# Transformer layer with two attention branches, adaptive norm and gated convolutional FFN

A Trainium2 kernel in Tile, and a series of changes to it. Each change is traced through the code, then its result is given.

The kernel runs one layer over 1024 prompt tokens and 32 sample tokens, in stages called in order by `run`. Most products split both operands into a high and a low F32R part, and `mm3` adds three TensorE matmuls into one PSUM bank. Most raw weights stream through "wr" tiles of pool `W`, and `wsplit` turns most of these into "wh" and "wl" with ScalarE and VectorE. In `stage_merge` the output projection is summed in groups of chunks by `nat`; in `stage_up` the generator `up` computes each gate chunk from seven block products, with `up(0)` and `up(1)` interleaved at their `yield`. Semaphores are derived from tile accesses, and a tile waits for a free slot of its tag, which its holder gives up after its last reader.

## The inputs

The reference program's inputs, by name, type and shape:

~~~text
x_prompt: float32 [1, 1024, 1024]
x_sample: float32 [1, 32, 1024]
cache_mla_ckv: float32 [1, 1, 512, 256]
cache_mla_krope: float32 [1, 1, 512, 32]
cache_sb_k: float32 [1, 1, 512, 8, 64]
cache_sb_v: float32 [1, 1, 512, 8, 64]
state_ffn_conv: float32 [1, 1, 2, 5632]
c_prompt: float32 [1, 1024]
c_sample: float32 [1, 1024]
w_ada: float32 [1, 1024, 6144]
b_ada: float32 [1, 6144]
g_pre_mix: float32 [1, 1024]
g_post_mix: float32 [1, 1024]
g_pre_ffn: float32 [1, 1024]
g_post_ffn: float32 [1, 1024]
w_in: float32 [1, 1024, 4256]
g_q_lat: float32 [1, 384]
w_uq: float32 [1, 384, 768]
g_kv_lat: float32 [1, 256]
w_uk: float32 [1, 256, 512]
w_uv: float32 [1, 256, 512]
w_proj_a: float32 [1, 512, 1024]
w_proj_b: float32 [1, 512, 1024]
w_out: float32 [1, 1024, 1024]
w_up: float32 [1, 1024, 5632]
conv_w: float32 [1, 3, 5632]
conv_b: float32 [1, 5632]
w_down: float32 [1, 2816, 1024]
~~~

## The kernel

This version passes the check below. Parts that the changes do not touch are left out, as marked.

~~~python
import numpy as np
from contextlib import ExitStack
import concourse.bass as bass
import concourse.tile as tile
from concourse import mybir
F32 = mybir.dt.float32
F32R = mybir.dt.float32r
BF16 = mybir.dt.bfloat16
AF = mybir.ActivationFunctionType
ALU = mybir.AluOpType
AX = mybir.AxisListType
PSUM = bass.MemoryType.PSUM
DRAM = bass.MemoryType.DRAM
P = 128
D = 1024
KT = 8
TP = 1024
TS = 32
T = TP + TS
NB = 352
PAST = 512
KS = PAST + TS
NH = 8
FF = 2816
NCH = FF // P
EPS = 1e-6
NEG = -1e30
N_IN = 4256
BIG = 1056
NK = 2
UW = 1060
YW = 1058
HC = 528
UT = 1060
class K:
    def __init__(self, tc, a, ctx):
        self.tc, self.nc, self.a, self.ctx = tc, tc.nc, a, ctx
        self.n = 0
        self.in_w = []
    def nm(self, s):
        self.n += 1
        return f"{s}_{self.n}"
    BUFS = {"A": 5, "Q": 3, "big": 3, "o": 2, "QZ": 1, "t": 5, "mh": 3, "ml": 3, "ada": 1, "G": 1, "Gs": 1, "xs": 1, "jk": 1, "s": 3, "pv": 1, "tr": 2, "mm": 2, "KSm": 1, "VSm": 1, "ObH": 1, "ObL": 1}
    def tl(self, pool, shape, dt=F32, tag=None):
        return pool.tile(shape, dt, tag=tag, name=self.nm(tag or "t"), bufs=self.BUFS.get(tag))
    def bank(self, tag):
        return self.tl(self.ps, [P, 512], F32, tag)
    def hi(self, out, in_, scale=1.0):
        self.nc.scalar.activation(out, in_, AF.Identity, scale=scale)
    def lo(self, out, full, hi):
        self.nc.vector.tensor_tensor(out, full, hi.bitcast(F32), ALU.subtract)
    def mm3(self, ps, lh, ll, rh, rl, start, stop):
        m = self.nc.tensor.matmul
        m(ps, lh, rh, start=start, stop=False)
        m(ps, lh, rl, start=False, stop=False)
        m(ps, ll, rh, start=False, stop=stop)
    def wload(self, parts):
        nc = self.nc
        raw = self.tl(self.W, [P, 1024], F32, "wr")
        for c0, n, src, k in parts:
            nc.sync.dma_start(raw[:, c0 : c0 + n].rearrange("p (k c) -> p k c", k=k), src)
        return raw
    def wsplit(self, raw, n=1024):
        h = self.tl(self.W, [P, 1024], F32R, "wh")
        l = self.tl(self.W, [P, 1024], F32R, "wl")
        self.hi(h[:, :n], raw[:, :n])
        self.lo(l[:, :n], raw[:, :n], h[:, :n])
        return h, l
    def rstd(self, ss, n, rows):
        nc = self.nc
        v = self.tl(self.sm, [P, 1], F32, "rv")
        r = self.tl(self.sm, [P, 1], F32, "rs")
        nc.gpsimd.tensor_scalar(v[:rows], ss[:rows], 1.0 / n, EPS, ALU.mult, ALU.add)
        nc.gpsimd.tensor_tensor(r[:rows], v[:rows], self.mhalf[:rows], ALU.pow)
        return r
    def sumsq(self, src, rows, pool, tag, width=1024):
        junk = self.tl(pool, [P, width], F32, tag)
        junk = (junk.bitcast(BF16) if width == 512 else junk)[:, : src.shape[-1]]
        ss = self.tl(self.sm, [P, 1], F32, "ss")
        self.nc.scalar.activation(junk[:rows], src, AF.Square, accum_out=ss[:rows])
        return ss
    def consts(self):
        nc, a = self.nc, self.a
        nc.scalar.preload_act_table_set("natural_log_exp_and_others")
        c = self.cp = self.ctx.enter_context(self.tc.tile_pool(name="const", bufs=1))
        self.sm = self.ctx.enter_context(self.tc.tile_pool(name="small", bufs=4))
        self.ps = self.ctx.enter_context(self.tc.tile_pool(name="ps", bufs=2, space=PSUM))
        self.dr = self.ctx.enter_context(self.tc.tile_pool(name="scratch", bufs=1, space=DRAM))
        self.W = self.ctx.enter_context(self.tc.tile_pool(name="w", bufs=2))
        def ct(shape, dt=F32, name="c"):
            return c.tile(shape, dt, name=self.nm(name))
# ... lines 92 to 113 left out
    def rows_T(self, ps, v, srcs, dma):
        for r0, n, x in srcs:
            dma(v[r0 : r0 + n], x.rearrange("(k p) -> k p", p=P))
        n = v.shape[0]
        self.nc.tensor.transpose(ps[:, :n], v, self.idt[:n, :n])
        return ps[:, :n]
# ... lines 120 to 130 left out
    def ada_prep(self, tp):
# ... lines 132 to 147 left out
        self.cT = self.cp.tile([P, 8, 32], F32, name="cT")
        nc.vector.memset(self.cT, 0.0)
        nc.vector.tensor_copy(self.cT[:, :, 0:2], ps[:, 0:16].rearrange("p (j k) -> p k j", j=2))
        self.gtd = self.dr.tile([2, 2, D], F32, name="gtd")
# ... lines 152 to 182 left out
    def gain(self, out, v, g0, k0=0, n=8):
        k = slice(k0, k0 + n)
        self.nc.vector.scalar_tensor_tensor(
            out[:, k], self.adaT[:, v, k], 1.0, self.gvT[:, g0 + k0 : g0 + k0 + n].unsqueeze(2).broadcast_to([P, n, 2]),
            ALU.add, ALU.mult)
# ... lines 188 to 240 left out
    def quarters(self, dst, src, eng=None):
        for j in range(4):
            c = slice(j * 256, j * 256 + 256)
            if eng is None:
                self.nc.sync.dma_start(dst[32 * j : 32 * j + 32], src[:, c])
            else:
                eng.dma_start(dst[:, c], src[32 * j : 32 * j + 32])
    def rstd_s(self, f, tp):
        nc = self.nc
        junk = self.tl(tp, [P, 512], F32, "hf")[:, :256]
        ss = self.tl(self.sm, [P, 1], F32, "ss")
        nc.scalar.activation(junk, f, AF.Square, accum_out=ss)
        ps = self.bank("tr")
        nc.tensor.matmul(ps[:, 0:1], self.sel, ss, start=True, stop=True)
        tot = self.tl(self.sm, [P, 1], F32, "tot")
        nc.vector.tensor_copy(tot, ps[:, 0:1])
        return self.rstd(tot, D, P)
    def new_H(self):
        self.Hp = self.tc.alloc_tile_pool(name=self.nm("H"), bufs=1, side="right", reuse_waits="tile")
        self.Hht = self.Hp.tile([P, KT, T], F32R, name=self.nm("hh"))
        self.Hlt = self.Hp.tile([P, KT, T], F32R, name=self.nm("hl"))
        self.Hh = [self.Hht[:, k] for k in range(KT)]
        self.Hl = [self.Hlt[:, k] for k in range(KT)]
    def stage_h(self):
# ... lines 265 to 267 left out
        with self.tc.tile_pool(name="st_h", bufs=2, reuse_waits="tile") as tp, self.tc.tile_pool(name="wada", bufs=8, reuse_waits="tile") as wp:
            self.ada_prep(tp)
            xts = []
            def load(t):
                x = self.tl(wp, [P, D], F32, "x")
                nc.sync.dma_start(x, a["x_prompt"][0, t * P : (t + 1) * P])
                nc.vector.tensor_scalar(x, x, self.rstd(self.sumsq(x, P, tp, "jk0", 1024), D, P), None, ALU.mult)
                xts.append(x)
            def norm(t, hf):
                self.norm_T(t, xts[t : t + 4] if t < 8 else [xs], self.g1, 0, tp, 4 * hf, 4 * hf + 4)
# ... lines 278 to 297 left out
    def mtile(self, wh, wl, xh, xl, blocks, nk, tags="mm"):
        tags = tags.split()
        for i, (c0, n) in enumerate(blocks):
            ps = self.bank(tags[i % len(tags)])
            for k in range(nk):
                self.mm3(ps[:, :n], wh[:, k], wl[:, k], xh[k][:, c0 : c0 + n], xl[k][:, c0 : c0 + n],
                         k == 0, k == nk - 1)
            yield c0, n, ps
    BLK = ((0, NB), (NB, NB), (2 * NB, NB))
    def w_in_tile(self, c0):
        if self.in_w:
            return self.in_w.pop(0)
        raw = self.wload([(0, 1024, self.a["w_in"][0, :, c0 : c0 + P].rearrange("(k p) c -> p k c", p=P), 8)])
        h, l = self.wsplit(raw)
        v = lambda t: t.rearrange("p (k c) -> p k c", k=8)
        return v(h), v(l)
    def to_natural(self, f, outs, ev):
        nc = self.nc
        for t0 in (0, 4, 8):
            tr = self.bank("tr")
            n = 4 if t0 < 8 else 1
            for j in range(n):
                r = P if t0 < 8 else TS
                nc.tensor.transpose(tr[:r, j * P : j * P + P], f[:, (t0 + j) * P : (t0 + j) * P + r], self.idt)
            ev(tr, t0, n, P if t0 < 8 else TS)
    def sb_pair(self, p):
# ... lines 324 to 367 left out
        V = self.tl(self.Sp, [P, 8, 2, P], F32R, "V")
# ... lines 369 to 372 left out
        def vsplit(st, tr, t0, n, r):
            if t0 < 8:
                sv = st.rearrange("r (j h d) -> r j h d", j=4, h=2)
                nc.vector.tensor_copy(V[:, t0 : t0 + 4, :, 0:64], sv)
                nc.vector.tensor_tensor(V[:, t0 : t0 + 4, :, 64:128], sv,
                                        V[:, t0 : t0 + 4, :, 0:64].bitcast(F32), ALU.subtract)
            else:
                nc.gpsimd.tensor_copy(self.vsb[:, p * P : p * P + P], st[:r, :P])
        self.to_natural(vf, None, ev_out("v", vsplit))
        def score(h, ps, i, c0, n, last):
            q = slice(i * P, (i + 1) * P)
            Q, KH, KL = (Qe, KHe, KLe) if h == 0 else (Qo, KHo, KLo)
            nc.tensor.matmul(ps[:, :n], Q[:, q], KH[:, c0 : c0 + n], start=True, stop=False)
            if last:
                d = i * P - c0
                nc.tensor.matmul(ps[:, d : d + P], self.idb, self.msk[:, 0:P], start=False, stop=False)
            nc.tensor.matmul(ps[:, :n], Q[:, q], KL[:, c0 : c0 + n], start=False, stop=True)
# ... lines 390 to 393 left out
    def sb_weights(self, pieces, w):
        nc = self.nc
        A = self.tl(self.At, [P, TP], F32, "A")
# ... lines 397 to 409 left out
    def mla_weights(self, pieces, w):
        nc = self.nc
        B = self.tl(self.At, [P, TP], F32, "A")
# ... lines 413 to 476 left out
    def ptrans_sample(self, B):
        nc = self.nc
        PT = self.tl(self.At, [P, TP], F32, "A")
        tr = self.bank("tr")
        for j in range(4):
            nc.tensor.transpose(tr[:, j * P : j * P + P], B[:, j * P : j * P + P], self.idt)
        nc.scalar.copy(PT[:, 0:512], tr)
        tr = self.bank("tr")
        nc.tensor.transpose(tr[:TS, :P], B[:, 512:544], self.idt)
        nc.scalar.copy(PT[:TS, 512:640], tr[:TS, :P])
        return PT
# ... lines 488 to 498 left out
    def sb_sample(self, b):
        nc, a = self.nc, self.a
        os = self.osb
        QZ = self.tl(self.sm2, [P, 4, 64], F32, "QZ")
# ... lines 503 to 532 left out
        B = self.sb_weights(pieces, KS)
        PT = self.ptrans_sample(B)
        def vals(kt, pp):
            if kt < 4:
                return cv[:, kt * 256 + pp * P : kt * 256 + pp * P + P]
            return self.vsb[:, (2 * b + pp) * P : (2 * b + pp + 1) * P]
# ... lines 539 to 542 left out
    def gates(self, ms):
        nc = self.nc
        for m in ms:
            wh, wl = self.w_in_tile(2208 + m * P)
            if self.ada_todo:
                self.ada_step(2, self.W, self.At)
            for c0, n, ps in self.mtile(wh, wl, self.Hh, self.Hl, self.BLK, KT):
                g = self.tl(self.At, [P, 512], F32, "nat")
                nc.vector.tensor_copy(g[:, :n], ps[:, :n])
                nc.gpsimd.dma_start(self.gd[m, :, c0 : c0 + n], g[:, :n])
    def att_pools(self):
        nc = self.nc
        self.sm2 = self.At = self.tc.alloc_tile_pool(name="att", bufs=2, reuse_waits="tile")
# ... lines 556 to 558 left out
        for i in range(1):
            h = self.At.tile([P, 512], F32R, name=self.nm("ptd"), bufs=1)
            l = self.At.tile([P, 512], F32R, name=self.nm("ptd"), bufs=1)
# ... lines 562 to 565 left out
        self.qt = self.At.tile([P, T], F32, name="qt", bufs=1)
        nc.sync.dma_start(self.qt, self.a["k_ropeq"])
        self.obd, self.oad = ([self.dr.tile([P, T], F32, name=f"{n}{k}") for k in range(4)] for n in ("ob", "oa"))
        self.gd = self.dr.tile([16, P, T], F32, name="gd")
        self.pbd = self.dr.tile([8, P, T], F32, name="pbd")
        self.x1d = self.dr.tile([8, P, D], F32, name="x1d")
        self.x1s = self.dr.tile([P, 256], F32, name="x1s")
    def stage_sb(self):
        nc = self.nc
        S = self.Sp = self.tc.alloc_tile_pool(name="sb", bufs=2, reuse_waits="tile")
        self.qsb = S.tile([P, 4, TS], F32, name="qsb", bufs=1)
        self.ksb = S.tile([P, 4, TS], F32, name="ksb", bufs=1)
        self.vsb = S.tile([TS, 512], F32, name="vsb", bufs=1)
        self.osb = S.tile([P, 4, TS], F32, name="osb", bufs=1)
        self.KLz = [S.tile([P, TP], F32R, name=self.nm("KLz"), bufs=1) for _ in range(2)]
# ... lines 581 to 611 left out
    def stage_lat(self):
        nc, a = self.nc, self.a
        L = self.Lp = self.tc.alloc_tile_pool(name="lat", bufs=1, reuse_waits="tile")
        t1 = lambda w, dt=F32R: L.tile([P, w], dt, name=self.nm("lat"))
# ... lines 616 to 622 left out
        self.QZm = L.tile([P, 4, 64], F32, name="QZm")
        self.QRm = L.tile([P, 8, TS], F32, name="QRm")
        lp = self.tc.alloc_tile_pool(name="lt", bufs=2, reuse_waits="tile")
        def latent(m0, n, pool, tag):
            f = []
            for m in range(m0, m0 + n):
                x = self.tl(pool, [P, T], F32, tag)
                f.append(x)
                wh, wl = self.w_in_tile(m * P)
                for c0, n_, ps in self.mtile(wh, wl, self.Hh, self.Hl, self.BLK, KT):
                    nc.scalar.copy(x[:, c0 : c0 + n_], ps[:, :n_])
            return f
# ... lines 635 to 663 left out
        KR = self.KR
# ... lines 665 to 704 left out
    def stage_mla(self):
        nc, a = self.nc, self.a
        M = self.tc.alloc_tile_pool(name="mla", bufs=2, side="right", reuse_waits="tile")
        qt = self.qt
        QZ, QR = self.QZm, self.QRm
        nc.vector.memset(QZ, 0.0)
        KHs = [M.tile([P, TP], F32R, name=self.nm("KH"), bufs=1) for _ in range(NK)]
        KLs = [M.tile([P, TP], F32R, name=self.nm("KL"), bufs=1) for _ in range(NK)]
# ... lines 713 to 716 left out
        for p in range(4):
# ... lines 718 to 732 left out
            QH, QL = [], []
            KH, KL = ([x[(2 * p + e) % NK] for e in range(2)] for x in (KHs, KLs))
# ... lines 735 to 752 left out
            if p % 2 == 0:
                hf = p // 2
                raw = self.wload([(0, 512, a["w_uv"][0, :, hf * 256 : hf * 256 + 256]
                                   .rearrange("(k p) c -> p k c", p=P), 2)])
                h, l = self.wsplit(raw, 512)
# ... lines 758 to 769 left out
            def score(e, ps, i, c0, n, last):
                q, c = slice(i * P, (i + 1) * P), slice(c0, c0 + n)
                m = nc.tensor.matmul
                m(ps[:, :n], QH[e][:, q], KH[e][:, c], start=True, stop=False)
                m(ps[:, :n], QH[e][:, q], KL[e][:, c], start=False, stop=False)
                if last:
                    d = i * P - c0 + 64
                    m(ps[:, d : d + 64], self.idb, self.mk64, start=False, stop=False)
                m(ps[:, :n], QL[e][:, q], KH[e][:, c], start=False, stop=True)
            if p % 2:
                self.mla_sample(p // 2, M, QZ, QR)
# ... lines 781 to 786 left out
    def mla_sample_keys(self, M):
        nc, a = self.nc, self.a
        CSh, CSl = ([t[:, k, :] for k in range(2)] for t in
                    (self.tl(M, [P, 2, KS], F32R, g) for g in ("ObH", "ObL")))
        cc = self.tl(self.At, [P, TP], F32, "A")
        nc.sync.dma_start(cc.rearrange("p (t c) -> p t c", t=4),
                          a["cache_mla_ckv"][0, 0].rearrange("(t p) c -> p t c", p=P))
        for k in range(2):
            tr = self.bank("tr")
            for t in range(4):
                nc.tensor.transpose(tr[:, t * P : t * P + P], cc[:, t * 256 + k * P : t * 256 + k * P + P], self.idt)
            self.hi(CSh[k][:, :PAST], tr)
            self.lo(CSl[k][:, :PAST], tr, CSh[k][:, :PAST])
# ... lines 800 to 803 left out
    def mla_sample(self, b, M, QZ, QR):
        nc, a = self.nc, self.a
        CSh, CSl = self.mla_sample_keys(M)
        if b == 0:
            self.osm = self.sm2.tile([P, 4, TS], F32, name=self.nm("os"), tag="os", bufs=1)
        KSm = self.tl(M, [P, 2, KS], F32, "KSm")
        VSm = self.tl(M, [P, 5, 256], F32, "VSm")
        bc = slice(b * 256, b * 256 + 256)
        raw = self.wload([(0, 512, a["w_uk"][0, :, bc].rearrange("(k p) c -> p k c", p=P), 2),
                          (512, 512, a["w_uv"][0, :, bc].rearrange("(k p) c -> p k c", p=P), 2)])
        h, l = (x.rearrange("p (s k c) -> p s k c", s=2, k=2) for x in self.wsplit(raw))
# ... lines 815 to 826 left out
        for j in range(2):
            c = slice(j * 272, j * 272 + 272)
            ps = self.tl(self.ps, [P, 512], F32, "s")
            nc.tensor.matmul(ps[:, :272], QR[64:128, 4 * b : 4 * b + 4].rearrange("p h q -> p (h q)"),
                             self.KR[64:128, c], start=True, stop=False, skip_group_check=True)
            for pp in range(2):
                nc.tensor.matmul(ps[64 * pp : 64 * pp + 64, :272], QZ[:, 2 * b + pp], KSm[:, pp, c],
                                 start=False, stop=True, skip_group_check=True)
            pieces.append((ps, j * 272, 272))
        PT = self.ptrans_sample(self.mla_weights(pieces, KS))
        def vals(kt, pp):
            r = P if kt < 4 else TS
            return VSm[:r, kt, pp * P : pp * P + P]
# ... lines 840 to 843 left out
    def proj_b(self, i, M):
        nc, a = self.nc, self.a
        NQ = T // 4
# ... lines 847 to 849 left out
        for k in range(4):
            f = self.tl(self.At, [P, 512], F32, "nat")[:, :NQ]
            nc.sync.dma_start(f, self.obd[k][:, c0 : c0 + NQ])
            self.hi(oh[:, k], f)
            self.lo(ol[:, k], f, oh[:, k])
        for m in range(KT):
            raw = self.wload([(0, 512, a["w_proj_b"][0, :, m * P : m * P + P].rearrange("(k p) c -> p k c", p=P), 4)])
            h, l = (x[:, :512].rearrange("p (k c) -> p k c", k=4) for x in self.wsplit(raw, 512))
            for _, n, ps in self.mtile(h, l, [oh[:, k] for k in range(4)], [ol[:, k] for k in range(4)], ((0, NQ),), 4):
                g = self.tl(self.At, [P, 512], F32, "nat")
                nc.scalar.copy(g[:, :n], ps[:, :n])
                nc.gpsimd.dma_start(self.pbd[m, :, c0 : c0 + n], g[:, :n])
    def natural(self, facc, lhs, ws, first, done=None, tags="s"):
        nc = self.nc
        n = 0
        self.added = [None, None]
        for t in range(8):
            tk = slice(t * P, t * P + P)
            for h in range(2):
                hs = slice(h * 512, h * 512 + 512)
                ps = self.bank(tags.split()[n % len(tags.split())])
                n += 1
                for i, ((lh, ll), (wh, wl)) in enumerate(zip(lhs, ws)):
                    self.mm3(ps, lh[:, tk], ll[:, tk], wh[:, hs], wl[:, hs], i == 0, i == len(lhs) - 1)
                if first:
                    nc.scalar.copy(facc[t][:, hs], ps)
                else:
                    self.added[h] = nc.vector.tensor_tensor(facc[t][:, hs], facc[t][:, hs], ps, ALU.add).ins
            if done:
                done(t)
    def natural_s(self, facc, lhs, ws, first, done=None):
        nc = self.nc
        ps = self.bank("pv")
        mm = [(x, w) for x, wl in zip(lhs, ws) for w in wl]
        for i, (x, w) in enumerate(mm):
            for j in range(4):
# ... lines 886 to 889 left out
        else:
            nc.vector.tensor_tensor(facc[8], facc[8], ps[:, :256], ALU.add)
        if done:
            done(8)
    def new_facc(self, pool):
        return [pool.tile([P, D] if t < 8 else [P, 256], F32, name=self.nm("facc")) for t in range(9)]
    def dsplit(self, pool, raw, tags="dh dl"):
        h, l = (self.tl(pool, [P, D], F32R, g) for g in tags.split())
        self.hi(h, raw)
        self.lo(l, raw, h)
        return h, l
    def gate_rows(self, i, gname, G, Gs, tmp, tmps):
        nc, g = self.nc, self.a[gname][0]
        nc.sync.dma_start(G, self.gtd[i, 0].partition_broadcast(P))
        nc.sync.dma_start(tmp, g.partition_broadcast(P))
        nc.vector.tensor_tensor(G, G, tmp, ALU.mult)
        for j in range(4):
            r, c = slice(32 * j, 32 * j + 32), slice(256 * j, 256 * j + 256)
            nc.sync.dma_start(Gs[r], self.gtd[i, 1, c].partition_broadcast(32))
            nc.sync.dma_start(tmps[r], g[c].partition_broadcast(32))
        nc.vector.tensor_tensor(Gs, Gs, tmps, ALU.mult)
    def post(self, f, rs, G, x, eng=None):
        nc = self.nc
        nc.vector.scalar_tensor_tensor(f, f, rs, G, ALU.mult, ALU.mult)
        (eng or nc.vector).tensor_tensor(f, f, x, ALU.add)
    def stage_merge(self):
        nc, a = self.nc, self.a
        E = self.E = self.tc.alloc_tile_pool(name="acc", bufs=1, reuse_waits="tile")
        facc = self.facc = self.new_facc(E)
        E3 = self.E3 = self.tc.alloc_tile_pool(name="work", bufs=2, reuse_waits="tile")
        O = self.tc.alloc_tile_pool(name="mrgo", bufs=1, side="right", reuse_waits="tile")
        m0 = [self.tl(E3, [P, T], F32R, g) for g in ("mh", "ml")]
        xo = {n: O.tile([P, T], F32R, name=self.nm("o" + n)) for n in "h0 h3 l3 l2 l0 h1 l1 h2".split()}
        xh, xl = ([xo[f"{c}{k}"] for k in range(4)] for c in "hl")
        for k in range(4):
            f = self.tl(E3, [P, UW], F32, "t")[:, :T]
            nc.sync.dma_start(f, self.oad[k])
            self.hi(xh[k], f)
            self.lo(xl[k], f, xh[k])
        lhs, lhs_s, ws = [], [], []
        def nat(n, first=False, done=None):
            b = lambda x: x.bitcast(F32)
            self.natural_s(facc, lhs_s[:n], [(b(h), b(l)) for h, l in ws[:n]], first, done)
            self.natural(facc, lhs[:n], ws[:n], first, done)
            del lhs[:n], lhs_s[:n], ws[:n]
        for m in range(KT):
            mc = slice(m * P, (m + 1) * P)
            raw = self.wload([(0, 512, a["w_proj_a"][0, :, mc].rearrange("(k p) c -> p k c", p=P), 4)])
            h, l = (x[:, :512].rearrange("p (k c) -> p k c", k=4) for x in self.wsplit(raw, 512))
            gs = []
            for s in (0, 1):
                g = self.tl(E3, [P, UW], F32, "t")[:, :T]
                nc.sync.dma_start(g, self.gd[8 * s + m])
                nc.scalar.activation(g, g, AF.Sigmoid)
                gs.append(g)
            mh, ml = m0 if m == 0 else [self.tl(E3, [P, T], F32R, g) for g in ("mh", "ml")]
            ga, gb = gs
            pb = self.tl(E3, [P, UW], F32, "t")[:, :T]
            nc.sync.dma_start(pb, self.pbd[m])
            nc.vector.tensor_tensor(gb, gb, pb, ALU.mult)
            for c0, n, ps in self.mtile(h, l, xh, xl, self.BLK, 4, "mm tr"):
                c = slice(c0, c0 + n)
                nc.vector.tensor_tensor(ga[:, c], ps[:, :n], ga[:, c], ALU.mult)
            nc.vector.tensor_tensor(ga, ga, gb, ALU.add)
            self.hi(mh, ga)
            self.lo(ml, ga, mh)
            ms = self.tl(E3, [P, TS], F32, "gs")
            nc.vector.tensor_copy(ms, ga[:, TP:T])
            lhs.append((mh, ml))
            lhs_s.append(ms)
            raw = self.tl(self.W, [P, D], F32, "wr")
            nc.sync.dma_start(raw, a["w_out"][0, mc])
            ws.append(self.dsplit(E3, raw, "dh dl" if m % 3 < 2 else "dr dr"))
            if m in (2, 4, 6):
                nat(2 if m < 6 else 1, m == 2)
        O.release()
        H = self.Hp = self.tc.alloc_tile_pool(name="h2", bufs=1, side="right", reuse_waits="tile")
        self.B1h, self.B1l, self.B2h, self.B2l = (H.tile([P, 4, HC], F32R, name=self.nm("B")) for _ in range(4))
        Fp = self.Fp = self.tc.alloc_tile_pool(name="h2f", bufs=1, side="right", reuse_waits="tile")
        self.f2 = Fp.tile([P, KT, HC], F32, name="f2")
        G = self.tl(E3, [P, UW], F32, "t")[:, :D]
        tmp = self.tl(E3, [P, UW], F32, "t")[:, :D]
        Gs = self.tl(E3, [P, 256], F32, "Gs")
        xs, tmps = (self.tl(E3, [P, 512], F32, g)[:, :256] for g in ("jk", "hf"))
        self.gate_rows(0, "g_post_mix", G, Gs, tmp, tmps)
        xn, rs = [], []
        def done(t):
            f = facc[t]
            if t == 8:
                self.quarters(xs, a["x_sample"][0])
                self.post(f, self.rstd_s(f, E3), Gs, xs)
                nc.gpsimd.dma_start(self.x1s, f)
                nc.vector.tensor_scalar(xs, f, self.rstd_s(f, E3), None, ALU.mult)
                self.norm_2(8, [xs], E3)
                return
            rs.append(self.rstd(self.sumsq(f, P, E3, "jk", 512), D, P))
            if t:
                with self.tc.issue_after(self.added[1]):
                    resid(t - 1)
            if t == 7:
                resid(7)
        def resid(t):
            f = facc[t]
            x = self.tl(E3, [P, UW], F32, "t")[:, :D]
            nc.sync.dma_start(x, a["x_prompt"][0, t * P : (t + 1) * P])
            self.post(f, rs[t], G, x, None)
            nc.sync.dma_start(self.x1d[t], f)
            self.hi(x, f, self.rstd(self.sumsq(f, P, E3, "jk", 512), D, P))
            xn.append(x)
            if t % 2:
                self.norm_2(t - 1, xn[-2:], E3)
        self.up_raw = [self.w_up(0)]
        self.up_set = [self.wsplit(self.up_raw[0])]
        nat(3, False, done)
        E3.release()
        E.release()
    def norm_2(self, t0, xs, tp):
        nc, g = self.nc, self.g2
        if t0 < 8:
            c = (t0 % 4) * P
            cs = slice(c, c + 256)
            for k in range(0, KT, 2):
                tr = self.bank("tr")
                f = self.tl(tp, [P, 512], F32, "hf").rearrange("p (k c) -> p k c", k=2) if t0 < 4 else self.f2[:, k : k + 2, cs]
                for e in range(2):
                    kc = slice((k + e) * P, (k + e) * P + P)
                    for j, x in enumerate(xs):
                        o = e * 256 + j * P
                        nc.tensor.transpose(tr[:, o : o + P], x[:, kc], self.idt)
                for e in range(2):
                    nc.scalar.activation(f[:, e], tr[:, e * 256 : e * 256 + 256], AF.Identity,
                                         bias=self.adaT[:, 3, k + e, 0:1], scale=g[:, k + e, 0:1])
                if t0 < 4:
                    h, l = (x[:, k % 4 : k % 4 + 2, cs] for x in ((self.B1h, self.B1l) if k < 4 else (self.B2h, self.B2l)))
                    nc.vector.tensor_copy(h, f)
                    self.lo(l, f, h)
        else:
            tr = self.bank("tr")
            for c in range(2):
                nc.tensor.transpose(tr[:, c * P : c * P + P], xs[0][:, c * P : c * P + P], self.idt)
            f = self.tl(tp, [P, 512], F32, "hf")[:, :256].rearrange("p (k t) -> p k t", t=TS)
            for k in range(KT):
                j, c = k // 2, k % 2
                nc.scalar.activation(f[:, k], tr[:, c * P + 32 * j : c * P + 32 * j + 32],
                                     AF.Identity, bias=self.adaT[:, 3, k, 1:2], scale=g[:, k, 1:2])
            for k, h, l in ((0, self.B1h, self.B1l), (4, self.B2h, self.B2l)):
                x, h, l = f[:, k : k + 4, 0:16], h[:, :, 512:HC], l[:, :, 512:HC]
                nc.vector.tensor_copy(h, x)
                self.lo(l, x, h)
            nc.vector.tensor_copy(self.f2[:, :, 512:HC], f[:, :, 16:32])
    def w_up(self, cc, raw=None):
        if raw is None:
            raw = self.tl(self.W, [P, 1024], F32, "wr")
        self.nc.sync.dma_start(raw.rearrange("p (k c) -> p k c", k=8),
                               self.a["w_up"][0, :, cc * P : cc * P + P].rearrange("(k p) c -> p k c", p=P))
        return raw
    HB = ((0, 256), (256, 272))
    def stage_up(self):
        nc, a = self.nc, self.a
        F = self.F = self.tc.alloc_tile_pool(name="ffn", bufs=1, reuse_waits="tile")
        f2, B1h, B1l, B2h, B2l = self.f2, self.B1h, self.B1l, self.B2h, self.B2l
        T4, B4, T2, T1, T3 = ([F.tile([P, 4, HC], F32R, name=self.nm("T")) for _ in range(2)] for _ in range(5))
        bufs = {"u": 5, "S": 2, "q1": 1, "q2": 1, "q3": 1, "wh": 1, "wl": 1, "gs": 4}
        def tl(shape, dt, tag):
            return F.tile(shape, dt, tag=tag, name=self.nm(tag), bufs=bufs[tag])
        self.ftl = tl
        self.B = ((B1h, B1l), (B2h, B2l), T2, T1, T3, T4, B4)
        def both(d, c, x):
            self.hi(d[0][:, :, c], x)
            self.lo(d[1][:, :, c], x, d[0][:, :, c])
        for c0, n in ((0, 256), (256, 256), (512, 16)):
            c = slice(c0, c0 + n)
            tmp = lambda: tl([P, UT], F32, "u")[:, : 4 * n].rearrange("p (k c) -> p k c", k=4)
            lo_, hi_ = f2[:, 0:4, c], f2[:, 4:8, c]
            t1, t2, t3, t4 = tmp(), tmp(), tmp(), tmp()
# ... lines 1065 to 1077 left out
        self.Rp = self.tc.alloc_tile_pool(name="dn", bufs=1, side="right", reuse_waits="tile")
        self.facc_s = F.tile([P, 256], F32, name="facc_s")
        self.gdn = self.dr.tile([NCH, P, TP], F32, name="gdn")
        self.n_set = 0
        def split(raw, n=1024):
            self.n_set += 1
            if self.n_set == 1:
                return self.up_set.pop()
            if self.n_set % 3 == 0:
                h, l = (tl([P, 1024], F32R, g) for g in ("wh", "wl"))
                self.hi(h[:, :n], raw[:, :n])
                self.lo(l[:, :n], raw[:, :n], h[:, :n])
                return h, l
            return self.wsplit(raw, n)
        def part(s, i):
            return [x[:, 512 * i : 512 * i + 512].rearrange("p (k c) -> p k c", k=4) for x in s]
        def prod(ps, n, w, x, c, first):
            m = nc.tensor.matmul
            for k in range(4):
                m(ps[:, :n], w[0][:, k], x[0][:, k, c], start=first and k == 0, stop=False, skip_group_check=True)
                m(ps[:, :n], w[0][:, k], x[1][:, k, c], start=False, stop=False, skip_group_check=True)
                m(ps[:, :n], w[1][:, k], x[0][:, k, c], start=False, stop=k == 3, skip_group_check=True)
        def where(half, blk):
            c0, n = self.HB[blk]
            m = min(n, 512 - c0)
            yield slice(0, m), slice(2 + 512 * half + c0, 2 + 512 * half + c0 + m)
            if m < n:
                yield slice(m, n), slice(1028 + 16 * half, 1044 + 16 * half)
        def up(ch):
            X, Y, Z = [None] * 2, [None] * 2, [None] * 2
            q = [[None] * 2 for _ in range(3)]
            add = nc.vector.tensor_tensor
            xt = ("mm", "tr")[ch % 2]
            ra = self.up_raw.pop() if ch == 0 else self.w_up(ch, tl([P, UT], F32, "u")[:, :1024] if ch == 1 else None)
            us = []
            for cc in (ch, NCH + ch):
                u = tl([P, UT], F32, "u")
                nc.gpsimd.memset(u[:, 0:2], 0.0)
                nc.gpsimd.tensor_copy(u[:, 1026:1028], self.cvT[:, 4:6, cc])
                us.append(u)
            ua, ub = us
            q1, q2, q3 = (tl([P, HC], F32, g) for g in ("q1", "q2", "q3"))
            cs = [slice(c0, c0 + n) for c0, n in self.HB]
            ns = [n for _, n in self.HB]
            def plus(u, half, b, ps, q):
                c0 = self.HB[b][0]
                for s, d in where(half, b):
                    add(u[:, d], ps[:, s], q[:, c0 + s.start : c0 + s.stop], ALU.add)
            A = split(ra)
            for b in range(2):
                X[b] = self.bank(xt)
                prod(X[b], ns[b], part(A, 0), self.B[0], cs[b], True)
                nc.scalar.copy(q1[:, cs[b]], X[b][:, : ns[b]])
            for b in range(2):
                Y[b] = self.bank("s")
                prod(Y[b], ns[b], part(A, 1), self.B[1], cs[b], True)
                plus(ua, 0, b, Y[b], q1)
            yield
            if ch == 1:
                ra = self.w_up(ch)
            rb = self.w_up(NCH + ch)
            S1, S2 = (tl([P, 1024], F32, "S") for _ in range(2))
            add(S1[:, 512:], rb[:, :512], rb[:, 512:], ALU.add)
            add(S1[:, :512], S1[:, 512:], ra[:, :512], ALU.subtract)
            A = split(S1)
            add(S2[:, :512], ra[:, :512], rb[:, :512], ALU.subtract)
            add(S2[:, 512:], ra[:, 512:], S1[:, :512], ALU.subtract)
            for b in range(2):
                prod(X[b], ns[b], part(A, 0), self.B[2], cs[b], False)
                nc.scalar.copy(q2[:, cs[b]], X[b][:, : ns[b]])
            for b in range(2):
                Z[b] = self.bank("s")
                prod(Z[b], ns[b], part(A, 1), self.B[3], cs[b], True)
            A = split(S2)
            for b in range(2):
                prod(X[b], ns[b], part(A, 0), self.B[4], cs[b], False)
                nc.scalar.copy(q3[:, cs[b]], X[b][:, : ns[b]])
                plus(ub, 1, b, Z[b], q3)
            A4 = split(rb[:, 512:], 512)
            for b in range(2):
                prod(X[b], ns[b], part(A4, 0), self.B[5], cs[b], False)
                for s, d in where(0, b):
                    nc.scalar.copy(ub[:, d], X[b][:, s])
            for b in range(2):
                prod(Z[b], ns[b], part(A, 1), self.B[6], cs[b], False)
                plus(ua, 1, b, Z[b], q2)
            ys = []
            for u, cc in zip(us, (ch, NCH + ch)):
                nc.gpsimd.tensor_copy(self.CV[:, 0:2, cc], u[:, 1024:1026])
                nc.gpsimd.tensor_copy(self.CV[:, 2:4, cc], u[:, 1058:1060])
                y = tl([P, UT], F32, "u")[:, :YW]
                nc.scalar.activation(y, u[:, 2:1060], AF.Identity, bias=self.cvT[:, 3, cc : cc + 1],
                                     scale=self.cvT[:, 2, cc : cc + 1])
                for w in (1, 0):
                    nc.vector.scalar_tensor_tensor(y, u[:, w : w + YW], self.cvT[:, w, cc : cc + 1], y,
                                                   ALU.mult, ALU.add)
                ys.append(y)
            ya, yb = ys
            nc.scalar.activation(ya, ya, AF.Gelu_apprx_tanh)
            nc.vector.tensor_tensor(ya, ya, yb, ALU.mult)
            nc.gpsimd.dma_start(self.gdn[ch], ya[:, :TP])
            gs = tl([P, TS], F32, "gs")
            nc.vector.tensor_copy(gs, ya[:, 1026:1058])
            self.gs.append((ch, gs))
        self.gs = []
        first = [up(0), up(1)]
        for _ in range(2):
            for u in first:
                next(u, None)
        for ch in range(2, NCH):
            for _ in up(ch):
                pass
            if ch % 4 == 3 or ch == NCH - 2:
                self.down_s()
    def dn(self):
        return self.Rp.tile([P, D], F32, tag="dr", name=self.nm("dr"), bufs=4)
    def down_s(self, done=None):
        nc, a = self.nc, self.a
        ws = []
        for ch, _ in self.gs:
            raw = self.dn()
            nc.sync.dma_start(raw, a["w_down"][0, ch * P : ch * P + P])
            ws.append((raw,))
        facc = [None] * 8 + [self.facc_s]
        self.natural_s(facc, [g for _, g in self.gs], ws, self.gs[0][0] == 0, done)
        self.gs.clear()
    def stage_down(self):
        nc, a, tl = self.nc, self.a, self.ftl
        slots = []
        for x in [y for pair in self.B for y in pair]:
            x = x.rearrange("p k c -> p (k c)")
            slots.append((x[:, 0:1024].rearrange("p (k c) -> p k c", k=2), x[:, 1024:2048].rearrange("p (k c) -> p k c", k=2)))
        units = {}
        def weights(n):
            h, kk = divmod(n, NCH // 2)
            raw = tl([P, UT], F32, "u")[:, :1024].rearrange("p (k c) -> p k c", k=2)
            nc.sync.dma_start(raw, a["w_down"][0, kk * 256 : kk * 256 + 256, h * 512 : h * 512 + 512]
                              .rearrange("(k p) c -> p k c", p=P))
            wh, wl = units[n] = slots[n % len(slots)]
            self.hi(wh, raw)
            self.lo(wl, raw, wh)
        chunks = ((0, 8), (8, 8), (16, 6))
        def gates(t, k0, n):
            raw = self.tl(self.W, [P, 1024], F32, "wr")
            nc.sync.dma_start(raw[:, : n * P].rearrange("p (k c) -> p k c", k=n),
                              self.gdn[k0 : k0 + n, :, t * P : t * P + P].rearrange("k p c -> p k c"))
            return [x.rearrange("p (k c) -> p k c", c=P) for x in self.wsplit(raw, n * P)]
        def product(h, t, tag, w=None):
            ps = self.bank(tag)
            for k0, n in chunks:
                gh, gl = gates(t, k0, n)
                for k in range(n):
                    kk = k0 + k
                    if kk % 2 == 0 and w is not None:
                        weights(w + kk // 2)
                    wh, wl = units[h * 11 + kk // 2]
                    self.mm3(ps, gh[:, k], gl[:, k], wh[:, kk % 2], wl[:, kk % 2], kk == 0, kk == NCH - 1)
            return ps
        tr = self.bank("tr")
        st = tl([P, UT], F32, "u")[:44, :512]
        for j in range(4):
            nc.tensor.transpose(tr[:44, j * P : j * P + P], self.CV[:, j], self.idt)
# ... lines 1240 to 1243 left out
        f0, ss0 = [], self.F.tile([P, 8], F32, name="ss0")
        for t in range(8):
# ... lines 1246 to 1248 left out
            x = f[:, t % 2 * 512 : t % 2 * 512 + 512]
            f0.append(x)
            nc.vector.tensor_copy(x, ps)
            nc.scalar.activation(tl([P, HC], F32, "q1")[:, :512], ps, AF.Square, accum_out=ss0[:, t : t + 1])
# ... lines 1253 to 1260 left out
        for t in range(8):
            x = tl([P, UT], F32, "u")[:, :D]
            nc.sync.dma_start(x, self.x1d[t])
            ps = product(1, t, ("s", "mm")[t % 2], 11 if t == 0 else None)
# ... lines 1265 to 1267 left out
            r = self.rstd(s, D, P)
            y = tl([P, UT], F32, "u")[:, :D]
            for c, f in ((hi, ps), (lo, f0[t])):
                nc.vector.scalar_tensor_tensor(y[:, c], f, r, G[:, c], ALU.mult, ALU.mult)
# ... lines 1272 to 1276 left out
    def sample_out(self):
# ... lines 1278 to 1281 left out
        xs = tl([P, HC], F32, "q3")[:, :256]
        def done(_):
            f = self.facc_s
            for j in range(4):
# ... lines 1286 to 1298 left out
            self.quarters(a["y_s"][0], f, nc.gpsimd)
        self.down_s(done)
    def run(self, upto=99):
        self.consts()
        self.stage_h()
        self.att_pools()
        self.stage_sb()
        self.stage_lat()
        self.stage_mla()
        self.stage_merge()
        self.stage_up()
        self.stage_down()
def body(tc, a):
    with ExitStack() as ctx:
        K(tc, a, ctx).run()
_INS = ["x_prompt", "x_sample", "cache_mla_ckv", "cache_mla_krope", "cache_sb_k", "cache_sb_v", "state_ffn_conv",
        "c_prompt", "c_sample", "w_ada", "b_ada", "g_pre_mix", "g_post_mix", "g_pre_ffn", "g_post_ffn", "w_in",
        "g_q_lat", "w_uq", "g_kv_lat", "w_uk", "w_uv", "w_proj_a", "w_proj_b", "w_out", "w_up", "conv_w", "conv_b",
        "w_down"]
_OUTS = [("y_p", (1, TP, D)), ("y_s", (1, TS, D)),
# ... lines 1319 to 1322 left out
def _constants():
# ... lines 1324 to 1327 left out
    c, s = np.cos(ang).astype(f).T, np.sin(ang).astype(f).T
    cc, ss = np.concatenate([c, c]), np.concatenate([-s, s])
    scale = f(96 ** -0.5)
    ropeq = (np.concatenate([np.ones((64, T), f), cc, ss]) * scale).astype(f)
    ropek = np.concatenate([cc, cc, ss, ss]).astype(f)
    i, j = np.arange(P)[:, None], np.arange(P)[None, :]
    m1 = np.where(j < i, f(0), f(NEG)).astype(f)
# ... lines 1335 to 1338 left out
def kernel(**inputs):
    import concourse.bacc as _bacc
    from concourse.bass_utils import run_bass_kernel_spmd as _run
    nc = _bacc.Bacc("TRN2", target_bir_lowering=False, num_devices=1)
    host = {n: np.ascontiguousarray(inputs[n]) for n in _INS}
    host.update(_constants())
    arrays, a = {}, {}
    for n, x in host.items():
        arrays[f"in_{n}_dram"] = x
        a[n] = nc.dram_tensor(f"in_{n}_dram", x.shape, mybir.dt.from_np(x.dtype), kind="ExternalInput").ap()
    for i, (n, shape) in enumerate(_OUTS):
        a[n] = nc.dram_tensor(f"out_{i}_dram", shape, F32, kind="ExternalOutput").ap()
# ... lines 1351 to 1355 left out
~~~

## The check

Each version is built for the chip and then run in the instruction-level simulator with its race detector on. The run must end, and the outputs must be finite and agree with the reference within bounds. A version can fail by a data race (a PSUM bank conflict among them), a semaphore race, a deadlock, NaN or inf, wrong values, a read of memory that it has not written, or a refusal by the build. The simulator fills memory that was never written with NaN and refuses most reads of bytes that still belong to an earlier tile. Tile gives a tile its slot at its first write; tiles of one tag take their slots in the order in which the code first writes them, while other ready work may be reordered; a deadlock over slots is found when the kernel is built.

## Change 1, to the kernel above

~~~diff
--- before.py
+++ after.py
@@ -1037,12 +1037,8 @@
                 nc.vector.tensor_copy(h, x)
                 self.lo(l, x, h)
             nc.vector.tensor_copy(self.f2[:, :, 512:HC], f[:, :, 16:32])
-    def w_up(self, cc, raw=None):
-        if raw is None:
-            raw = self.tl(self.W, [P, 1024], F32, "wr")
-        self.nc.sync.dma_start(raw.rearrange("p (k c) -> p k c", k=8),
-                               self.a["w_up"][0, :, cc * P : cc * P + P].rearrange("(k p) c -> p k c", p=P))
-        return raw
+    def w_up(self, cc):
+        return self.wload([(0, 1024, self.a["w_up"][0, :, cc * P : cc * P + P].rearrange("(k p) c -> p k c", p=P), 8)])
     HB = ((0, 256), (256, 272))
     def stage_up(self):
         nc, a = self.nc, self.a
@@ -1108,7 +1104,7 @@
             q = [[None] * 2 for _ in range(3)]
             add = nc.vector.tensor_tensor
             xt = ("mm", "tr")[ch % 2]
-            ra = self.up_raw.pop() if ch == 0 else self.w_up(ch, tl([P, UT], F32, "u")[:, :1024] if ch == 1 else None)
+            ra = self.up_raw.pop() if ch == 0 else self.w_up(ch)
             us = []
             for cc in (ch, NCH + ch):
                 u = tl([P, UT], F32, "u")
@@ -1133,8 +1129,6 @@
                 prod(Y[b], ns[b], part(A, 1), self.B[1], cs[b], True)
                 plus(ua, 0, b, Y[b], q1)
             yield
-            if ch == 1:
-                ra = self.w_up(ch)
             rb = self.w_up(NCH + ch)
             S1, S2 = (tl([P, 1024], F32, "S") for _ in range(2))
             add(S1[:, 512:], rb[:, :512], rb[:, 512:], ALU.add)
~~~

The change has `w_up` load through `wload` into a "wr" tile every time, and `up(1)` keeps that one load of `ra` across its `yield` instead of loading a "u" tile and reloading. Two things are to be checked: whether the two "wr" slots cover every raw tile alive while `up(0)` and `up(1)` interleave, and whether `wload` gives the layout that `part` reads.

`W` has `bufs=2` and "wr" has no entry in `BUFS`, so two slots serve all "wr" tiles. `first` runs `up(0)` to its `yield`, then `up(1)` to its `yield`, then the rest of `up(0)`. The `ra` of `up(0)`, loaded in `stage_merge`, and the `ra` of `up(1)` are both read again after the `yield`, so they hold both slots when `rb = self.w_up(NCH + ch)` of `up(0)` asks for a third.

The `ra` of `up(0)` is released after the `S1` and `S2` adds, and those that read it need that `rb`, directly or through `S1`. The `ra` of `up(1)` is released after its own adds, whose `S1` needs the `rb` of `up(1)`, a "wr" tile queued behind the waiting one. Both holders wait on the tile that waits for them.

`wload` with `(0, 1024, ..., 8)` puts row chunk k at columns 128k to 128k+127. `part` reads chunks 0 to 3 from the first 512 columns and 4 to 7 from the rest, so the layout is right. The slots deadlock the build.

Verdict: it deadlocks.

Result: the version deadlocked.

~~~text
DeadlockException: Deadlock detected!
Tile wr_2430_12392 (needed by I-12393, InstDMACopy from kernel.py::61) is waiting for a slot of tag 'wr' of pool 'w' (bufs=2); all of that tag's slots are held by wr_2257_11622, wr_2418_12320.
Tile dr_2619_14226 (needed by I-14227, InstDMACopy from kernel.py::1193) is waiting for a slot of tag 'dr' of pool 'dn' (bufs=4); all of that tag's slots are held by dr_2510_13224, dr_2511_13226, dr_2512_13228, dr_2513_13230.
If the tiles on a line above must be live at the same time, raise bufs= for their tag or give some of them another tag.
  line 1345, in kernel: with tile.TileContext(nc) as tc:
~~~

## Change 2, to the kernel above

~~~diff
--- before.py
+++ after.py
@@ -959,9 +959,9 @@
             lhs_s.append(ms)
             raw = self.tl(self.W, [P, D], F32, "wr")
             nc.sync.dma_start(raw, a["w_out"][0, mc])
-            ws.append(self.dsplit(E3, raw, "dh dl" if m % 3 < 2 else "dr dr"))
-            if m in (2, 4, 6):
-                nat(2 if m < 6 else 1, m == 2)
+            ws.append(self.dsplit(E3, raw, "dh dl" if m % 4 < 3 else "dr dr"))
+            if m in (2, 4):
+                nat(2, m == 2)
         O.release()
         H = self.Hp = self.tc.alloc_tile_pool(name="h2", bufs=1, side="right", reuse_waits="tile")
         self.B1h, self.B1l, self.B2h, self.B2l = (H.tile([P, 4, HC], F32R, name=self.nm("B")) for _ in range(4))
@@ -1000,7 +1000,7 @@
                 self.norm_2(t - 1, xn[-2:], E3)
         self.up_raw = [self.w_up(0)]
         self.up_set = [self.wsplit(self.up_raw[0])]
-        nat(3, False, done)
+        nat(4, False, done)
         E3.release()
         E.release()
     def norm_2(self, t0, xs, tp):
~~~

The change regroups the output projection in `stage_merge`, so that `nat` runs at `m` 2 and 4 and last over four chunks, with "dr" taken at every fourth `m`. Two things are to be checked: whether the three "mh" and "ml" slots can serve all chunks held for `nat(4, False, done)`, and whether the "dh" and "dl" slots can serve the weights held with them.

`BUFS` gives "mh" and "ml" three slots. `nat(2, m == 2)` consumes chunks 0 and 1 at `m` 2 and chunks 2 and 3 at `m` 4, so chunks 4 to 7 remain for `nat(4, False, done)`. Chunks 4, 5 and 6 fill the three slots. Chunk 7's `self.hi(mh, ga)` needs a fourth, yet every sum of that last `nat` includes chunk 7. Four chunks do not fit.

"dh" and "dl" are absent from `BUFS`, so the two slots of pool `work` apply. `m % 4 < 3` sends chunks 4, 5 and 6 to them. Chunk 6's `dsplit` therefore waits for chunk 4 or 5 to be released. `natural` reads those in 16 groups, each adding chunks 4, 5, 6, 7 into one "s" bank before it is evacuated. With three "s" banks, at most three groups start, and each stops at chunk 6. The later reads of chunks 4 and 5 never issue, so "dh" never frees and the circle closes. This is met before the "mh" fault, because chunk 6's `dsplit` precedes chunk 7's `mh` in the code.

Verdict: it deadlocks.

Result: the version deadlocked.

~~~text
DeadlockException: Deadlock detected!
Tile dh_2214_11429 (needed by I-11431, InstActivation from kernel.py::49) is waiting for a slot of tag 'dh' of pool 'work' (bufs=2); all of that tag's slots are held by dh_2167_11143, dh_2199_11359.
Tile wr_2413_12358 (needed by I-12359, InstDMACopy from kernel.py::1043) is waiting for a slot of tag 'wr' of pool 'w' (bufs=2); all of that tag's slots are held by wr_2213_11427, wr_2240_11532.
Tile mh_2221_11445 (needed by I-11493, InstActivation from kernel.py::49) is waiting for a slot of tag 'mh' of pool 'work' (bufs=3); all of that tag's slots are held by mh_2159_11089, mh_2191_11305, mh_2206_11375.
Tile s_2265_11668 (needed by I-11669, InstMatmult from kernel.py::54) is waiting for a slot of tag 's' of pool 'ps' (bufs=3); all of that tag's slots are held by s_2258_11619, s_2259_11633, s_2264_11654.
[cut]
~~~

## Change 3, to the kernel above

~~~diff
--- before.py
+++ after.py
@@ -1108,7 +1108,7 @@
             q = [[None] * 2 for _ in range(3)]
             add = nc.vector.tensor_tensor
             xt = ("mm", "tr")[ch % 2]
-            ra = self.up_raw.pop() if ch == 0 else self.w_up(ch, tl([P, UT], F32, "u")[:, :1024] if ch == 1 else None)
+            ra = self.up_raw.pop() if ch == 0 else self.w_up(ch)
             us = []
             for cc in (ch, NCH + ch):
                 u = tl([P, UT], F32, "u")
@@ -1133,8 +1133,6 @@
                 prod(Y[b], ns[b], part(A, 1), self.B[1], cs[b], True)
                 plus(ua, 0, b, Y[b], q1)
             yield
-            if ch == 1:
-                ra = self.w_up(ch)
             rb = self.w_up(NCH + ch)
             S1, S2 = (tl([P, 1024], F32, "S") for _ in range(2))
             add(S1[:, 512:], rb[:, :512], rb[:, 512:], ALU.add)
~~~

The change has `up(1)` load `ra` once, into a "wr" tile instead of a "u" tile, and drops the reload after its `yield`. Two things are to be checked: whether the five-slot "u" ring still frees its tiles in allocation order across `first`, and whether a "wr" slot can come free for the `rb` of `up(0)` while both `ra` tiles have reads to come.

`bufs["u"]` is 5. Up to the second `yield`, `up(0)` and `up(1)` hold `ua` and `ub` each, four slots. The first `y` of `up(0)` takes the fifth. The last reader of its `ua` is the `scalar_tensor_tensor` with `w` 0 into that `y`, so the second `y` takes that slot. The two `y` tiles of `up(1)` can follow into the slots of `ub` of `up(0)` and then `ua` of `up(1)`. So each `y` tile finds a free "u" slot.

"wr" has the two slots of pool `W`. One holds the `ra` of `up(0)`, loaded in `stage_merge`; the other now holds the `ra` of `up(1)`. After the yields, `up(0)` resumes and its `rb` needs a third. The first holder is read last by `add(S2[:, 512:], ra[:, 512:], S1[:, :512], ALU.subtract)`, and `S1` is built from that unloaded `rb`. The second holder is read by the same line in `up(1)`, which needs the `rb` of `up(1)`, a later tile of the tag. Neither slot can come free, so the build deadlocks at the `rb` of `up(0)`.

Verdict: it deadlocks.

Result: the version deadlocked.

~~~text
DeadlockException: Deadlock detected!
Tile wr_2430_12392 (needed by I-12393, InstDMACopy from kernel.py::1043) is waiting for a slot of tag 'wr' of pool 'w' (bufs=2); all of that tag's slots are held by wr_2257_11622, wr_2418_12320.
Tile dr_2619_14226 (needed by I-14227, InstDMACopy from kernel.py::1197) is waiting for a slot of tag 'dr' of pool 'dn' (bufs=4); all of that tag's slots are held by dr_2510_13224, dr_2511_13226, dr_2512_13228, dr_2513_13230.
If the tiles on a line above must be live at the same time, raise bufs= for their tag or give some of them another tag.
  line 1349, in kernel: with tile.TileContext(nc) as tc:
~~~

## Change 4, to the kernel above

~~~diff
--- before.py
+++ after.py
@@ -1037,12 +1037,8 @@
                 nc.vector.tensor_copy(h, x)
                 self.lo(l, x, h)
             nc.vector.tensor_copy(self.f2[:, :, 512:HC], f[:, :, 16:32])
-    def w_up(self, cc, raw=None):
-        if raw is None:
-            raw = self.tl(self.W, [P, 1024], F32, "wr")
-        self.nc.sync.dma_start(raw.rearrange("p (k c) -> p k c", k=8),
-                               self.a["w_up"][0, :, cc * P : cc * P + P].rearrange("(k p) c -> p k c", p=P))
-        return raw
+    def w_up(self, cc):
+        return self.wload([(0, 1024, self.a["w_up"][0, :, cc * P : cc * P + P].rearrange("(k p) c -> p k c", p=P), 8)])
     HB = ((0, 256), (256, 272))
     def stage_up(self):
         nc, a = self.nc, self.a
@@ -1108,7 +1104,7 @@
             q = [[None] * 2 for _ in range(3)]
             add = nc.vector.tensor_tensor
             xt = ("mm", "tr")[ch % 2]
-            ra = self.up_raw.pop() if ch == 0 else self.w_up(ch, tl([P, UT], F32, "u")[:, :1024] if ch == 1 else None)
+            ra = self.up_raw.pop() if ch == 0 else self.w_up(ch)
             us = []
             for cc in (ch, NCH + ch):
                 u = tl([P, UT], F32, "u")
~~~

The change has `w_up` always load through `wload` into a "wr" tile, including the first `ra` of `up(1)`, and keeps the reload after its `yield`. Two things are to be checked: whether that first `ra` has its last reader before the `rb` of `up(0)` needs its "wr" slot, and whether `wload` places the columns of `w_up` as the removed DMA did.

Before its `yield`, `up(1)` reads its first `ra` only in `A = split(ra)`. There `self.n_set` is 2, so `wsplit` runs, and its `hi` and `lo` are the only readers. They write a "wh" and "wl" pair; `up_set` holds one of the two pairs, and the other served the `w_proj_a` chunk of `m` 7, whose `mtile` products need nothing from `stage_up`. Neither reader needs `rb`, so that "wr" slot frees while the `ra` of `up(0)` holds the other, and the `rb` of `up(0)` enters it.

The `S1` and `S2` adds of `up(0)` then run and free its `ra`; the reload in `up(1)` takes that slot. `split(rb[:, 512:], 512)` is the last reader of the first `rb`, whose slot goes to the `rb` of `up(1)`.

`wload` slices `raw[:, 0:1024]` and rearranges it with `k=8`, from the same `w_up` columns on the same `nc.sync` queue. Row chunk k lands at columns 128k onward, as before. No remaining caller passes `raw`, and "u" serves one tile fewer.

Verdict: it passes the check.

Result: the version passed the check.

## Change 5, on top of change 4

~~~diff
--- before.py
+++ after.py
@@ -959,9 +959,9 @@
             lhs_s.append(ms)
             raw = self.tl(self.W, [P, D], F32, "wr")
             nc.sync.dma_start(raw, a["w_out"][0, mc])
-            ws.append(self.dsplit(E3, raw, "dh dl" if m % 3 < 2 else "dr dr"))
-            if m in (2, 4, 6):
-                nat(2 if m < 6 else 1, m == 2)
+            ws.append(self.dsplit(E3, raw, "dh dl" if m % 4 < 3 else "dr dr"))
+            if m in (2, 4):
+                nat(2, m == 2)
         O.release()
         H = self.Hp = self.tc.alloc_tile_pool(name="h2", bufs=1, side="right", reuse_waits="tile")
         self.B1h, self.B1l, self.B2h, self.B2l = (H.tile([P, 4, HC], F32R, name=self.nm("B")) for _ in range(4))
@@ -1000,7 +1000,7 @@
                 self.norm_2(t - 1, xn[-2:], E3)
         self.up_raw = [self.w_up(0)]
         self.up_set = [self.wsplit(self.up_raw[0])]
-        nat(3, False, done)
+        nat(4, False, done)
         E3.release()
         E.release()
     def norm_2(self, t0, xs, tp):
@@ -1129,8 +1129,6 @@
                 prod(Y[b], ns[b], part(A, 1), self.B[1], cs[b], True)
                 plus(ua, 0, b, Y[b], q1)
             yield
-            if ch == 1:
-                ra = self.w_up(ch)
             rb = self.w_up(NCH + ch)
             S1, S2 = (tl([P, 1024], F32, "S") for _ in range(2))
             add(S1[:, 512:], rb[:, :512], rb[:, 512:], ALU.add)
~~~

The change regroups `nat` in `stage_merge` to end on four chunks, with "dr" at every fourth `m`, and drops the reload of `ra` in `up(1)`. Two things are to be checked: whether "mh", "ml", "dh" and "dl" have slots for everything `nat(4, False, done)` reads, and whether the two "wr" slots suffice while `ra` of `up(1)` stays live through `up(0)`.

"mh" and "ml" have three slots; "dh" and "dl", absent from `BUFS`, have the two of pool `work`. The calls at `m` 2 and 4 consume chunks 0 to 3, so `nat(4, False, done)` reads chunks 4 to 7. `m % 4 < 3` gives "dh" to 4, 5 and 6. Chunk 6's `dsplit` waits for chunk 4 or 5, which `natural` reads in 16 groups. Each group needs chunk 6 before its "s" bank can empty, and three banks let only three groups start. Chunks 4 and 5 are never released: a circle. Chunk 7 also wants a fourth "mh" slot, but that comes later in the code.

"wr" has two slots. Chunk 6's `raw` keeps one, since `self.hi(h, raw)` has no "dh" to write, and `self.up_raw` keeps the other, so the `ra` of `up(1)` cannot load. The dropped reload is a second fault on its own: with both `ra` tiles live past their `yield`, the `rb` of `up(0)` has no slot, and its adds are what would free one. `stage_merge` comes first, so the build deadlocks there first.

Verdict: it deadlocks.

Result: the version deadlocked.

~~~text
DeadlockException: Deadlock detected!
Tile dh_2214_11429 (needed by I-11431, InstActivation from kernel.py::49) is waiting for a slot of tag 'dh' of pool 'work' (bufs=2); all of that tag's slots are held by dh_2167_11143, dh_2199_11359.
Tile wr_2401_12286 (needed by I-12287, InstDMACopy from kernel.py::61) is waiting for a slot of tag 'wr' of pool 'w' (bufs=2); all of that tag's slots are held by wr_2213_11427, wr_2240_11532.
Tile mh_2221_11445 (needed by I-11493, InstActivation from kernel.py::49) is waiting for a slot of tag 'mh' of pool 'work' (bufs=3); all of that tag's slots are held by mh_2159_11089, mh_2191_11305, mh_2206_11375.
Tile s_2265_11668 (needed by I-11669, InstMatmult from kernel.py::54) is waiting for a slot of tag 's' of pool 'ps' (bufs=3); all of that tag's slots are held by s_2258_11619, s_2259_11633, s_2264_11654.
[cut]
~~~
